# A change to a kernel

A Trainium2 kernel in raw Bass. Each change is traced through the code before it is run; then its result is given, and at the end why.

## The inputs

From the reference program:

~~~python
D_MODEL = 1024
BATCH = 1
SEQ = 256
DEPTH = 1
D_MIX = D_MODEL
D_CONF = D_MIX // 4
D_ATT = D_MIX // 4
D_SC = D_MIX // 4
D_POOL = D_MIX - D_CONF - D_ATT - D_SC
HEAD_DIM = 64
N_ATT_HEADS = D_ATT // HEAD_DIM
CONF_KERNEL = 31
SC_KERNEL = 3
POOL_WINDOWS = (2, 4, 8, 16)
N_POOL_GROUPS = len(POOL_WINDOWS)
POOL_GROUP_DIM = D_POOL // N_POOL_GROUPS
D_FF = 4 * D_MODEL
D_PLE = 256
Q_BLOCK = 128
EPS = 1e-6
SPLITS = (2 * D_CONF, D_ATT, D_ATT, D_ATT, N_ATT_HEADS, D_SC, D_SC, D_SC, D_POOL)
D_IN = sum(SPLITS)
SPLIT_IDX = tuple(int(s) for s in np.cumsum(SPLITS)[:-1])
DEPTH_2 = 2
N_EVEN = (DEPTH_2 + 1) // 2
N_ODD = DEPTH_2 // 2
ROPE_THETA = 10000.0
MLA_HEADS = 8
MLA_Q_LORA = 384
MLA_KV_LORA = 256
MLA_NOPE = 64
MLA_ROPE = 32
MLA_V = 64
DIFF_HEADS = 4
DIFF_HD = 64
DIFF_V = 2 * DIFF_HD
A_IN = MLA_Q_LORA + MLA_KV_LORA + MLA_ROPE + 2 * DIFF_HEADS * 2 * DIFF_HD + DIFF_HEADS * DIFF_V
A_MIX = MLA_HEADS * MLA_V + DIFF_HEADS * DIFF_V
SSM_HEADS = 8
def setup_inputs(seed=0):
    out = dict(first_inputs(seed))
    for name, value in second_inputs(seed + 1).items():
        if name != "x":
            out[name + "_2"] = value
    return out
def setup_inputs(seed=0):
    import zlib
    import numpy as np
    out = dict(_drawn_inputs(seed))
    spreads = {}
    factors = {'b_forget': 8.0,
     'conf_ln_g': 2.872,
     'conf_ln_b': 7.677,
     'pool_scale': 2.773,
     'g_ple_pre': 5.235,
     'a_q_norm_2': 8.0,
     'a_kv_norm_2': 8.0,
     'a_lq1_2': 5.757,
     'a_lk1_2': 200.0,
     'a_subln_2': 9.11,
     's_conv_b_2': 6.762,
     's_d_2': 200.0,
     's_norm_2': 39.65,
     'h_g_norm_2': 72.714,
     'h_lower_bound_2': 8.0,
     'norm_ffn_2': 5.936,
     'a_lq2_2': 5.433,
     'a_lk2_2': 4.901,
     's_dt_bias_2': 8.0,
     's_a_log_2': 8.0}
    for name, (base, spread) in spreads.items():
        noise = np.random.default_rng([zlib.crc32(name.encode()), seed]).standard_normal(out[name].shape)
        drawn = base * np.exp(spread * noise) if base else spread * noise
        out[name] = jnp.asarray(drawn.astype(out[name].dtype))
    for name, factor in factors.items():
        out[name] = (out[name] * factor).astype(out[name].dtype)
    return out
~~~

## The kernel

This version passes the check below. Parts that the changes do not touch are left out, as marked.

~~~python
from contextlib import ExitStack
import numpy as np
import concourse.bass as bass
from concourse import mybir
ALU = mybir.AluOpType
ACT = mybir.ActivationFunctionType
F32 = mybir.dt.float32
F32R = mybir.dt.float32r
BF16 = mybir.dt.bfloat16
I32 = mybir.dt.int32
AX = mybir.AxisListType.X
EPS = 1e-6
# ... lines 13 to 15 left out
NW = 4
SCN = 11136
# ... lines 18 to 58 left out
    def up(self, name, *step):
        s, by = STEPS_OF.get(name, name), 16 if name.startswith("dma") else 1
        n = self.now.get(s, 0) + by
        self.now[s] = n
        assert self.value.setdefault((name, step), n) == n, (name, step)
        return self.semaphore(s), by
    def at(self, name, *step):
        return self.semaphore(STEPS_OF.get(name, name)), self.value[name, step] if self.filled else 1
# ... lines 67 to 74 left out
HALF = (slice(0, 512), slice(512, 1024))
def tokens(tb):
    return slice(128 * tb, 128 * tb + 128)
def program(nc, D, out):
    with ExitStack() as ctx:
        def sb(name, shape, dt=F32):
            return ctx.enter_context(nc.sbuf_tensor(name, shape, dt))
# ... lines 82 to 87 left out
        up, at = tally.up, tally.at
        ps = [ctx.enter_context(nc.psum_tensor(f"ps{i}", [128, 512], F32)) for i in range(8)]
        cst = sb("cst", [128, C_N])
        prm = sb("prm", [128, P_N])
        rows = sb("rows", [128, 2, 1024])
        srow = sb("srow", [128, 264])
        h = sb("h", [128, 2, 1024])
        xf = sb("xf", [128, 8, 256])
        xhl = sb("xhl", [128, 8, 2, 256], F32R)
        xh, xl = (xhl[:, :, i, :] for i in range(2))
        hs = sb("hs", [128, 2, 1024])
# ... lines 99 to 106 stand in the diff
        fh_f, fl_f = (nc.alloc_sbuf_tensor_at(f"fs{i}", [128, 1536], F32, offset=at_f + 6144 * i) for i in range(2))
        f6, l6 = (y[:, :, :].rearrange("p a (k n) -> p (a k) n", k=2) for y in (fh, fl))
        idb = sb("idb", [128, 128], BF16)
        mab = sb("mab", [128, 128], BF16)
        mtb = sb("mtb", [128, 128], BF16)
        st = sb("st", [128, 96])
        at_s = nc.sbuf_base
        SC = sb("SC", [128, SCN])
# ... lines 115 to 119 left out
        class Scratch:
            def __init__(self):
                self.at = 0
            def __call__(self, *dims):
                n = int(np.prod(dims))
                v = SC[:, self.at:self.at + n]
# ... lines 126 to 143 left out
        vs = sc(2, 256)
# ... lines 145 to 147 left out
        pv = sc(2, 256)
# ... lines 149 to 205 left out
        slots = []
# ... lines 207 to 216 left out
        SEG = {"a": 0, "b": 256, "q": 512, "k": 768, "v": 1024, "h": 1284, "sb": 1540, "c": 1796, "p": 2052}
        S = {}
        for n in ("a", "b", "q", "k", "v", "p", "h", "c", "sb"):
            S[n] = cols(w_in, SEG[n], 256)
        S["out"] = {i: krows(D["w_out"], 2 * i, 2) for i in (3, 2, 1, 0)}
        def mlp_slots(n, ups, down):
            got = [[] for _ in range(n)]
            for j in range(n + 3):
                if j < n:
                    got[j] += [cols(w, 256 * j, 256) for w in ups]
# ... lines 227 to 229 left out
        UP, DOWN = {}, {}
# ... lines 231 to 247 left out
        S["hq"] = [cols(sw, 1544 + 256 * i, 256) for i in range(2)]
        S["hg"] = [kcols(sw, 4 * i, 4, 3080, 512) for i in range(2)]
        S["sout"] = {i: krows(D["s_w_out_2"], 2 * i, 2) for i in (0, 1, 2, 3)}
        UP["f1"], DOWN["f1"] = mlp_slots(11, [D["ffn_gate_1"], D["ffn_up_1"]], D["ffn_down_1"])
        def halves_ready(i):
            return at("dve_lo", i)
# ... lines 254 to 262 stand in the diff
        ACC = {1: ((6, 0), (7, 2)), 2: ((6, 0), (3, 1)), 3: ((7, 2), (3, 1)), 4: ((4, 2), (7, 3)), 5: ((7, 1), (0, 2)),
               6: ((5, 2), (7, 1)), 7: ((7, 6), (0, 2))}
        TURN = {0: ((0, 1), (2, 3)), 1: ((4, 5), (6, 0)), 2: ((7, 2), (4, 5)), 3: ((6, 0), (6, 0)), 4: ((1, 0), (4, 2)),
                5: ((6, 5), (6, 5)), 6: ((6, 0), (5, 2))}
        LAST = {1: S["out"][0], 2: DOWN["ff"][15], 3: S["gate"][3], 4: S["aout"][1], 5: DOWN["f0"][10], 6: S["sout"][3],
                7: DOWN["f1"][10]}
        def sums_ready(n, tb, half):
            return at("pe_slot", LAST[n]) if (tb, half) == (1, 1) else at("pe_sums", n, tb, half)
        HEADS = {"ff": 4, "f0": 2, "f1": 2}
        HEAD = {"ff": ((3, 1), (4, 5)), "f0": ((6, 5), (1, 0)), "f1": ((3, 4), (6, 0))}
        RING = {"ff": ((7, 2), (4, 5)), "f0": ((3, 4), (6, 5)), "f1": ((1, 5), (3, 4))}
        NORM = {"ff": 1, "f0": 4, "f1": 6}
        def steps(i):
            if i >= 8:
                return ("logits", "exp", "scale", "turn", "mix")
            return ("logits", "exp", "scale") + (("sub", "turn", "mix", "norm", "back") if i % 2 else ())
# ... lines 279 to 289 left out
        def tensor(e):
            def mm(o, a, b, start, stop):
                return e.matmul(o, a, b, start=start, stop=stop, skip_group_check=True)
# ... lines 293 to 296 left out
            def turn(o, x):
                return e.transpose(o, x, C(C_ID))
            def weight(i):
                return [y.rearrange("p (k n) -> p k n", k=slots[i][1]) for y in (high_of(i), low_of(i))]
            def feat(i, o):
                wH, wL = weight(i)
                kt, nt = slots[i][1], slots[i][2] // 128
                e.wait_ge(*at("act_high", i))
                for t in range(nt):
                    c, y = slice(128 * t, 128 * t + 128), o[:, 256 * t:256 * t + 256]
                    for x in (xh, xl):
                        for k in range(kt):
                            mm(y, wH[:, k, c], x[:, k, :], x is xh and k == 0, False)
                    if t == 0:
                        e.wait_ge(*halves_ready(i))
                    for k in range(kt):
                        d = mm(y, wL[:, k, c], xh[:, k, :], False, k == kt - 1)
                d.then_inc(*up("pe_slot", i))
            def feat_parts(i, banks):
                wH, wL = weight(i)
                kt = slots[i][1]
                e.wait_ge(*at("act_high", i))
                for t in range(2):
                    c = slice(128 * t, 128 * t + 128)
                    for k in range(kt):
                        mm(ps[banks[t]][:, :], wH[:, k, c], xhl[:, k, :, :], k == 0, False)
                    if t == 0:
                        e.wait_ge(*halves_ready(i))
                    for k in range(kt):
                        d = mm(ps[banks[t]][:, 0:256], wL[:, k, c], xh[:, k, :], False, k == kt - 1)
                d.then_inc(*up("pe_slot", i))
            def tok(i, outs, tb, k0=0, first=True, final=True, x=(xh, xl), x_low=None):
                wH, wL = weight(i)
                kt, s = slots[i][1], tokens(tb)
                if tb == 0:
                    e.wait_ge(*at("act_high", i))
                for o, c in outs:
                    for k in range(kt):
                        mm(o, x[0][:, k0 + k, s], wH[:, k, c], first and k == 0, False)
                if x_low:
                    e.wait_ge(*x_low)
                for o, c in outs:
                    for k in range(kt):
                        mm(o, x[1][:, k0 + k, s], wH[:, k, c], False, False)
                if tb == 0:
                    e.wait_ge(*halves_ready(i))
                for o, c in outs:
                    for k in range(kt):
# ... lines 345 to 350 stand in the diff
            def norm_turn(n, tb):
                for c in range(2):
                    e.wait_ge(*(at("act_hs", n, c) if (n, tb) == (0, 1) or (n, tb, c) == (3, 1, 1) else at("dve_hs", n, tb, c)))
                    for k in range(4):
                        d = turn(ps[TURN[n][tb][c]][:, 128 * k:128 * k + 128],
                                 hs[:, tb, 512 * c + 128 * k:512 * c + 128 * k + 128])
                    d.then_inc(*up("pe_turned", n, tb, c))
            def project(n, sl, i, tb, order, x_low=None):
                tok(sl[i], sums(n, tb), tb, 2 * i, i == order[0], False, x_low=x_low)
            def project_half(n, sl, i, tb, half, x_low=None):
                s, c, o = tokens(tb), HALF[half], ps[ACC[n][tb][half]][:, :]
                wH, wL = weight(sl[i])
                if (tb, half) == (0, 0):
                    e.wait_ge(*at("act_high", sl[i]))
                for k in range(2):
                    mm(o, xh[:, 2 * i + k, s], wH[:, k, c], False, False)
                if x_low:
                    e.wait_ge(*x_low)
                for k in range(2):
                    mm(o, xl[:, 2 * i + k, s], wH[:, k, c], False, False)
                if (tb, half) == (0, 0):
                    e.wait_ge(*halves_ready(sl[i]))
                for k in range(2):
                    d = mm(o, xh[:, 2 * i + k, s], wL[:, k, c], False, k == 1)
                d.then_inc(*(up("pe_slot", sl[i]) if (tb, half) == (1, 1) else up("pe_sums", n, tb, half)))
            def project_end(n, sl, tb, half, order, x_low=None):
                s, c, o = tokens(tb), HALF[half], ps[ACC[n][tb][half]][:, :]
                for i in order[2:]:
                    wH, wL = weight(sl[i])
                    if (tb, half) == (0, 0):
                        e.wait_ge(*at("act_high", sl[i]))
                    for x in (xh, xl):
                        if x is xl and i == order[2] and x_low:
                            e.wait_ge(*x_low)
                        for k in range(2):
                            mm(o, x[:, 2 * i + k, s], wH[:, k, c], False, False)
                    if (tb, half) == (0, 0):
                        e.wait_ge(*halves_ready(sl[i]))
                    for k in range(2):
                        d = mm(o, xh[:, 2 * i + k, s], wL[:, k, c], False, i == order[3] and k == 1)
                    if (tb, half) == (1, 1):
                        d.then_inc(*up("pe_slot", sl[i]))
                if (tb, half) != (1, 1):
                    d.then_inc(*up("pe_sums", n, tb, half))
            def logits(o, q_, k_, extra=None):
                for q, (lo, n) in enumerate(((0, 128), (128, 256))):
                    c = slice(128 * q, 128 * q + 128)
# ... lines 398 to 402 left out
            def turn_map(o, p):
                for j in range(3):
                    d = turn(o[:, 128 * j:128 * j + 128], p[:, 128 * j:128 * j + 128])
                return d
            def first_mixer():
# ... lines 408 to 413 left out
                norm_turn(0, 0)
                warm(2)
                norm_turn(0, 1)
                warm(5)
                e.wait_ge(*at("act_xh", 0, 1, 1))
                wH, wL = weight(S["a"])
                for n, (w, x) in enumerate(((wH, xh), (wH, xl), (wL, xh))):
                    for t in range(2):
                        if n == 0:
                            e.wait_ge(*(at("act_high", 0) if t else at("act_first_high")))
                        elif n == 2:
                            e.wait_ge(*(halves_ready(S["a"]) if t else at("dve_first_low")))
                        elif t == 0:
                            e.wait_ge(*at("dve_xl", 0, 1, 1))
                        for k in range(8):
                            d = mm(ps[(4, 2)[t]][:, 0:256], w[:, k, 128 * t:128 * t + 128], x[:, k, :], n == 0 and k == 0,
                                   n == 2 and k == 7)
                d.then_inc(*up("pe_slot", S["a"]))
                feat(S["b"], ps[5])
                e.wait_ge(*at("dma_wf", 1))
                for k in range(8):
                    d = mm(ps[6][0:36, 0:256], wf[:, k, :], xf[:, k, :], k == 0, k == 7)
# ... lines 436 to 446 stand in the diff
                for t in range(2):
                    o = ps[(5, 4)[t]]
                    if t == 1:
                        e.wait_ge(*at("dve_glu", 0))
                    for i in range(2):
                        for tb in range(2):
                            d = mm(o[:, 256 * i:256 * i + 256], pv[:, tb, 128 * t:128 * t + 128], band[:, 2 * t + i, tb, :],
# ... lines 454 to 462 left out
                def forget_mix(i):
                    o, p, c = ps[(1, 3, 5, 1)[i]], PTf[:, i % 3, :], slice(128 * (i // 2), 128 * (i // 2) + 128)
                    e.wait_ge(*at("act_forget_turned", i))
                    mm(o[:, 0:128], vs[:, 0, c], p[:, 0:128], True, True)
                    mm(o[:, 128:256], vs[:, 0, c], p[:, 128:256], True, False)
                    mm(o[:, 128:256], vs[:, 1, c], p[:, 256:384], False, True).then_inc(*up("pe_forget_mixed", i))
# ... lines 469 to 505 left out
                feat(S["sb"], ps[3])
# ... lines 507 to 536 left out
                project(1, sl, 2, 1, order)
                e.wait_ge(*at("dve_mix_low", 1, 1))
                project(1, sl, 1, 1, order)
                e.wait_ge(*at("dve_mix_low", 0, 1))
                norm_turn(1, 0)
                project_half(1, sl, 0, 1, 0)
                project_half(1, sl, 0, 1, 1)
# ... lines 544 to 559 stand in the diff
                    tok(down[j], [(ps[ACC[s_next][tb][c]][:, :], HALF[c]) for c in halves], tb, 0, j == 0, False, x)
                def down_end(tb, half):
                    for j in range(n - 3, n):
                        wH, wL = weight(down[j])
                        if (tb, half) == (0, 0):
                            e.wait_ge(*halves_ready(down[j]))
                            e.wait_ge(*at("dve_hidden_low", l, j))
                        for k in range(2):
                            c = slice(256 * k + 128 * tb, 256 * k + 128 * tb + 128)
                            d = mm3(ps[ACC[s_next][tb][half]][:, :], fh[:, j % 3, c], fl[:, j % 3, c], wH[:, k, HALF[half]],
                                    wL[:, k, HALF[half]], False, j == n - 1 and k == 1)
                        if (tb, half) == (1, 1):
                            d.then_inc(*up("pe_slot", down[j]))
                    if (tb, half) != (1, 1):
                        d.then_inc(*up("pe_sums", s_next, tb, half))
                def down_end_blocks():
                    for j in range(n - 3, n):
                        wH, wL = weight(down[j])
                        if gated and j == n - 2:
                            norm_turn(s_next, 0)
                        for half in range(2):
                            for k in range(2):
                                c = slice(256 * k + 128, 256 * k + 256)
                                d = mm3(ps[ACC[s_next][1][half]][:, :], fh[:, j % 3, c], fl[:, j % 3, c], wH[:, k, HALF[half]],
                                        wL[:, k, HALF[half]], False, j == n - 1 and k == 1)
                            if (j, half) == (n - 1, 0):
                                d.then_inc(*up("pe_sums", s_next, 1, 0))
# ... lines 587 to 608 stand in the diff
                    e.wait_ge(*at("dve_head", l, 1, 0))
                    head_turn(1, 0, 4, 7)
                    down_block(0, 0, (1,))
                    e.wait_ge(*at("dve_head", l, 1, 1))
                    head_turn(1, 4, 2, 2)
                    head_turn(0, 6, 2, 4)
                    head_turn(1, 6, 2, 5)
                    e.wait_ge(*at("dve_head_low", l, 1, 0))
                    down_block(0, 1)
                for j in range(head, n):
                    if gated:
                        if j > head:
# ... lines 621 to 627 stand in the diff
                    else:
                        if j < head + 2:
                            e.wait_ge(*at("dve_head_low", l, *((1, 4), (1, 6))[j - head]))
                        else:
# ... lines 632 to 638 stand in the diff
                            e.wait_ge(*at("dve_hidden_low", l, j - 3))
                        elif gated:
                            e.wait_ge(*at("dve_head_low", l, 1, 0))
                        else:
                            e.wait_ge(*at("dve_head_low", l, 1, 4 if j - 3 < 3 else 6))
                        down_block(j - 3, 0)
                        down_block(j - 3, 1)
                for half in range(2):
                    down_end(0, half)
                if l != "f1":
# ... lines 649 to 652 left out
            def gate():
                bank, order = ((4, 5), (6, 0)), (0, 1, 2, 3)
                e.wait_ge(*at("dve_p_low"))
                d = tok(S["proj"], [(ps[bank[0][c]][:, :], HALF[c]) for c in range(2)], 0, x=phl)
                d.then_inc(*up("pe_proj"))
                norm_turn(2, 0)
                tok(S["proj"], [(ps[bank[1][c]][:, :], HALF[c]) for c in range(2)], 1, x=phl)
                e.wait_ge(*at("act_xh", 2, 0, 1))
                for i in order[:3]:
                    project(3, S["gate"], i, 0, order, at("dve_xl", 2, 0, 1) if i == order[0] else None)
                e.wait_ge(*at("act_embed", 0, 1))
                norm_turn(2, 1)
# ... lines 665 to 667 left out
                for i in order[:3]:
                    project(3, S["gate"], i, 1, order, at("dve_xl", 2, 1, 1) if i == order[0] else None)
                project_half(3, S["gate"], 3, 1, 0)
                e.wait_ge(*at("act_embed", 1, 1))
                norm_turn(3, 0)
                project_half(3, S["gate"], 3, 1, 1)
            def wide(n, names, banks):
                todo = [(name, i) for name in names for i in range(2)]
                e.wait_ge(*at("act_xh", n, 0, 1))
                for tb in range(2):
                    for name, i in todo:
# ... lines 679 to 682 left out
                        d = tok(S[name][i], [(ps[banks[name][tb]][:, :], slice(0, 512))], tb, 4 * i, i == 0, i == 1,
                                x_low=at("dve_xl", n, tb, 1) if (name, i) == todo[0] else None)
# ... lines 685 to 688 left out
            def attention():
# ... lines 690 to 772 left out
                def map_back(i):
# ... lines 774 to 781 left out
                    for tb in range(2):
                        turn(ps[BACK_BANK[i][tb]][:, 0:128], on[:, i // 2 % 2, 128 * tb:128 * tb + 128]).then_inc(
# ... lines 784 to 807 left out
                wH, wL = weight(S["ukv"])
                e.wait_ge(*at("dve_latent_low", 1, 1))
                e.wait_ge(*halves_ready(S["ukv"]))
# ... lines 811 to 819 left out
                d.then_inc(*up("pe_slot", S["ukv"]))
# ... lines 821 to 862 left out
            def recurrent():
# ... lines 864 to 931 left out
                def gated(tb):
# ... lines 933 to 1013 left out
        def scalar(e):
# ... lines 1015 to 1023 left out
            def highs(upto):
                while high[0] <= min(upto, len(slots) - 1):
                    i = high[0]
                    e.wait_ge(*at(f"dma_raw{i % NRAW}", i))
                    if i >= NW:
                        e.wait_ge(*at("pe_slot", i - NW))
                    e.activation(high_of(i), raw_of(i), ACT.Copy).then_inc(*up("act_high", i))
                    high[0] += 1
            def norm_high(n, tb):
                for c in range(2):
                    e.wait_ge(*at("dve_xf", n, tb, c))
                    e.activation(xh[:, 4 * c:4 * c + 4, tokens(tb)], xf[:, 4 * c:4 * c + 4, tokens(tb)], ACT.Copy).then_inc(
                        *up("act_xh", n, tb, c))
            def part_high(t0, t1, tb, step):
                e.activation(xh[:, t0:t1, tokens(tb)], xf[:, t0:t1, tokens(tb)], ACT.Copy).then_inc(*up("act_part_high", *step))
# ... lines 1039 to 1074 left out
            def first_mixer():
# ... lines 1076 to 1083 left out
                for t in range(2):
                    x, y = (z.rearrange("p (k n) -> p k n", k=8)[:, :, 128 * t:128 * t + 128] for z in (raw_of(0), high_of(0)))
                    e.activation(y, x, ACT.Copy).then_inc(*(up("act_high", 0) if t else up("act_first_high")))
# ... lines 1087 to 1090 left out
                for i, (o, c) in enumerate(((idb, C_ID), (mab, C_MA), (mtb, C_MT))):
                    e.activation(o[:, :], C(c), ACT.Copy).then_inc(*up("act_masks", i))
                e.wait_ge(*at("pe_slot", S["b"]))
# ... lines 1094 to 1099 left out
                R = slice(0, 36)
# ... lines 1101 to 1105 left out
                e.wait_ge(*at("pe_slot", S["q"]))
                for i in range(2):
                    r = slice(64 * i, 64 * i + 64)
                    e.activation(qm.rearrange("p (t i) n -> p t i n", i=2)[r, :, i, :],
                                 ps[7][r, :].rearrange("p (t n) -> p t n", t=2), ACT.Copy, scale=0.125).then_inc(*up("act_q", i))
                taps(10, 12)
# ... lines 1112 to 1122 stand in the diff
                e.activation(hsb, ps[3][:, :], ACT.Copy).then_inc(*up("act_short_h"))
                highs(9)
                taps(17, 19)
                for t in range(2):
                    e.wait_ge(*at("pe_band", t))
                    for i in range(2):
                        r = slice(64 * i, 64 * i + 64)
                        e.activation(dT[r, t, :], ps[(5, 4)[t]][r, 256 * i:256 * i + 256], ACT.Copy).then_inc(
# ... lines 1131 to 1137 left out
                def forget_turned(i):
# ... lines 1139 to 1141 left out
                    e.activation(PTf[:, i % 3, :], ps[(4, 5, 5, 4)[i]][:, 0:384], ACT.Copy).then_inc(*up("act_forget_turned", i))
                def forget_out(i):
                    r = slice(64 * (i % 2), 64 * (i % 2) + 64)
                    e.wait_ge(*at("pe_forget_mixed", i))
                    e.activation(xf[r, 2 + i // 2, :], ps[(1, 3, 5, 1)[i]][r, 0:256], ACT.Copy).then_inc(
# ... lines 1147 to 1173 left out
                e.wait_ge(*at("pe_slot", S["sb"]))
# ... lines 1175 to 1191 left out
                for t in range(2):
                    e.activation(csq[:, t, :], cacc[:, t, :], ACT.Silu, scale=P("ln_g", t), bias=P("ln_b", t)).then_inc(
# ... lines 1194 to 1200 left out
                e.activation(xf[:, 0:2, :], ps[3][:, :].rearrange("p (t n) -> p t n", t=2), ACT.Copy).then_inc(
# ... lines 1202 to 1210 left out
                highs(UP["ff"][2][0])
                post_squares(1, 1)
                highs(UP["ff"][3][0])
                norm_squares(1, 1)
            def ffn(l):
                ups, down, n, gated = UP[l], DOWN[l], len(DOWN[l]), l != "ff"
# ... lines 1217 to 1225 stand in the diff
                                 ACT.Copy).then_inc(*up("act_head_high", l, tb, t0))
                norm_high(s, 1)
                head_block(0)
                if gated:
                    highs(ups[0][1] + 3)
                    head_turned(0, 0, 4, 7)
                    highs(ups[1][1] + 3)
                else:
                    head_turned(0, 0, 4, 7)
                    head_turned(0, 4, 2, 2)
                    highs(ups[3][0] + 3)
                head_block(1)
                if gated:
                    highs(ups[2][1] + 3)
                    head_turned(1, 0, 4, 2)
                else:
# ... lines 1242 to 1244 left out
                    e.wait_ge(*at("pe_slot", down[0]))
                    head_turned(0, 6, 2, 4)
                    head_turned(1, 6, 2, 5)
                for j in range(head, n):
                    if j > head or not gated:
                        highs((down[j - 3] if j >= 3 else ups[j][-1]) + 3)
                    e.wait_ge(*at("dve_sum", l, j, 0, 1))
                    if j >= head + 2:
                        e.wait_ge(*at("dve_hidden", l, j - 2))
                    e.activation(rb[:, j % 2, :], (gsum if gated else usum)[:, j % 2, :],
                                 ACT.Silu if gated else ACT.Relu).then_inc(*up("act_hidden", l, j))
                    e.wait_ge(*at("dve_hidden", l, j))
                    if j >= 3:
                        e.wait_ge(*at("pe_slot", down[j - 3]))
                    e.activation(fh[:, j % 3, :], fb[:, j % 2, :], ACT.Copy).then_inc(*up("act_hidden_high", l, j))
                    if l == "ff" and j == n - 4:
                        e.wait_ge(*at("dma_pT"))
                        e.activation(phl[0][:, :, :], pT, ACT.Copy).then_inc(*up("act_p_high"))
                highs(down[n - 1] + 1)
            def gate():
                def embed(tb):
                    e.wait_ge(*(at("pe_slot", S["proj"]) if tb else at("pe_proj")))
                    for c in range(2):
                        e.activation(e0[:, tb, HALF[c]], ps[((4, 5), (6, 0))[tb][c]][:, :], ACT.Copy).then_inc(
# ... lines 1269 to 1296 left out
            def attention():
# ... lines 1298 to 1300 left out
                for j in range(2):
                    for tb in range(2):
                        s, v = tokens(tb), ps[((3, 7), (1, 2))[j][tb]][:, :].rearrange("p (k n) -> p k n", k=4)
                        e.wait_ge(*at("pe_roped", j, tb))
                        if j == 0:
                            for i in range(2):
                                r = slice(64 * i, 64 * i + 64)
                                e.activation(dqm.rearrange("p (k i) n -> p k i n", i=2)[r, :, i, s], v[r], ACT.Copy).then_inc(
                                    *up("act_dq", tb, i))
                        else:
                            e.activation(dkT[:, :, s], v, ACT.Copy).then_inc(*up("act_dk", tb))
# ... lines 1312 to 1314 left out
                e.wait_ge(*at("pe_slot", S["lat"][3]))
                for tb in range(2):
                    for c in range(2):
                        e.activation(lat[:, tb, 336 * c:336 * c + 336], ps[((4, 5), (6, 0))[tb][c]][:, 0:336], ACT.Copy).then_inc(
# ... lines 1319 to 1332 left out
                def map_turned(i):
# ... lines 1334 to 1342 left out
                    e.activation(o, ps[TURN_BANK[i]][:, 0:384], ACT.Copy).then_inc(*up("act_map_turned", i))
                def map_out(i):
# ... lines 1345 to 1352 left out
                    else:
                        r = slice(64 * (i % 2), 64 * (i % 2) + 64)
                        e.activation(xf[r, (i - 8) // 2, :], o[r, 0:256], ACT.Copy).then_inc(*up("act_latent_out", i))
# ... lines 1356 to 1362 left out
                e.wait_ge(*at("pe_slot", S["dv"][0]))
# ... lines 1364 to 1367 left out
                e.wait_ge(*at("pe_slot", S["dv"][1]))
                for tb in range(2):
                    e.activation(dvs[:, tb, :], ps[(3, 1)[tb]][:, :], ACT.Copy).then_inc(*up("act_dv", tb))
# ... lines 1371 to 1376 left out
                for i in range(2):
                    e.wait_ge(*at("pe_slot", S["uq"][i]))
                    e.wait_ge(*at("pe_latent_turned", 1, 1))
                    e.wait_ge(*at("dve_rope_read", "k", 1))
                    for tb in range(2):
                        v = ps[((7, 5), (6, 3))[tb][i]][:, 0:384].rearrange("p (a b) -> p a b", a=4)
                        o = qf[:, tb, 384 * i:384 * i + 384].rearrange("p (a b) -> p a b", a=4)
                        e.activation(o[:, :, 0:64], v[:, :, 0:64], ACT.Copy).then_inc(*up("act_q_latent", i, tb))
# ... lines 1385 to 1387 left out
                e.wait_ge(*at("pe_slot", S["ukv"]))
                for tb in range(2):
                    kv = kf[:, tb, :].rearrange("p (a b) -> p a b", a=8)
                    e.activation(kv[:, :, 0:64], ps[(7, 6)[tb]][:, :].rearrange("p (a b) -> p a b", a=8), ACT.Copy).then_inc(
                        *up("act_k_latent", tb))
                    e.activation(vm[:, tb, :], ps[(4, 5)[tb]][:, :], ACT.Copy).then_inc(*up("act_v_latent", tb))
                tick(6, do)
                for c in range(2):
                    for j, o in enumerate((qT, kT2)):
                        for tb in range(2):
                            e.wait_ge(*at("pe_qk_turned", j, tb, c))
                            e.activation(o[0:96, 4 * c:4 * c + 4, tokens(tb)],
                                         ps[((0, 7), (4, 6))[tb][j]][0:96, :].rearrange("p (k n) -> p k n", k=4),
                                         ACT.Copy).then_inc(*up("act_qk_turned", j, tb, c))
# ... lines 1402 to 1432 left out
            def between():
# ... lines 1434 to 1439 left out
            def recurrent():
# ... lines 1441 to 1444 left out
                def z_silu(tb):
                    e.wait_ge(*(at("pe_slot", S["z"][1]) if tb else at("pe_wide", "z")))
                    e.activation(sz[:, tb, :], ps[(3, 4)[tb]][:, :], ACT.Silu).then_inc(*up("act_z", tb))
                def hi_copy(tb):
                    e.wait_ge(*(at("pe_slot", S["hi"][1]) if tb else at("pe_wide", "hi")))
                    e.activation(hiv[:, tb, :], ps[(7, 1)[tb]][:, :], ACT.Copy).then_inc(*up("act_hi", tb))
# ... lines 1451 to 1460 left out
                for i in range(2):
                    v = ps[3 + i][:, :].rearrange("p (t n) -> p t n", t=2)
                    e.wait_ge(*at("pe_slot", S["hf"][i]))
# ... lines 1464 to 1468 left out
                def conv_silu(i):
                    for t in (2 * i, 2 * i + 1):
                        e.wait_ge(*at("dve_conv", t))
                        e.activation(xb[:, t, :], xb[:, t, :], ACT.Silu, bias=P("cb", t)).then_inc(*up("act_xb", t))
                for i in range(4):
                    e.wait_ge(*at("pe_slot", S["xbc"][i]))
                    e.activation(xf[:, 2 * i:2 * i + 2, :], ps[XBC_BANK[i]][:, :].rearrange("p (t n) -> p t n", t=2),
                                 ACT.Copy).then_inc(*up("act_xbc", i))
# ... lines 1477 to 1480 left out
                def queries(i):
                    e.wait_ge(*at("pe_slot", S["hq"][i]))
                    e.activation(hq[:, 2 * i:2 * i + 2, :], ps[(6, 0)[i]][:, :].rearrange("p (t n) -> p t n", t=2),
                                 ACT.Silu).then_inc(*up("act_hq", i))
# ... lines 1485 to 1503 left out
                e.activation(ST2, ps[7][:, :].rearrange("p (h n) -> p h n", h=4), ACT.Copy).then_inc(*up("act_between"))
# ... lines 1505 to 1520 left out
                for tb in range(2):
                    e.wait_ge(*(at("pe_slot", S["hg"][1]) if tb else at("pe_hg")))
                    e.activation(shg[:, tb, :], ps[(2, 5)[tb]][:, :], ACT.Silu).then_inc(*up("act_silu", tb))
# ... lines 1524 to 1557 left out
        def vector(e):
            low = [0]
            def lows(upto):
                while low[0] <= min(upto, len(slots) - 1):
                    i = low[0]
                    e.wait_ge(*at("act_high", i))
                    e.tensor_tensor(low_of(i), raw_of(i), high_of(i).bitcast(F32), ALU.subtract).then_inc(*up("dve_lo", i))
                    low[0] += 1
            def low_half(i, half):
# ... lines 1567 to 1569 left out
                if half == 0:
                    e.wait_ge(*at("act_high", i))
# ... lines 1572 to 1600 left out
            def norm_columns_low(n, tb):
                for c in range(2):
                    e.wait_ge(*at("act_xh", n, tb, c))
                    low_part(4 * c, 4 * c + 4, tb).then_inc(*up("dve_xl", n, tb, c))
# ... lines 1605 to 1648 left out
            def first_mixer():
# ... lines 1650 to 1665 left out
                for t in range(2):
                    x, y, z = (z.rearrange("p (k n) -> p k n", k=8)[:, :, 128 * t:128 * t + 128]
                               for z in (raw_of(0), high_of(0), low_of(0)))
                    e.wait_ge(*(at("act_high", 0) if t else at("act_first_high")))
# ... lines 1670 to 1716 left out
                def mix_low(i):
                    t0 = {3: 6, 2: 4, 0: 0, 1: 2}[i]
                    for tb in range(2):
                        e.wait_ge(*at("act_part_high", 1, i, tb))
                        low_part(t0, t0 + 2, tb).then_inc(*up("dve_mix_low", i, tb))
# ... lines 1722 to 1734 left out
                e.wait_ge(*at("pe_slot", S["c"]))
# ... lines 1736 to 1749 left out
                e.wait_ge(*at("pe_slot", S["sb"]))
# ... lines 1751 to 1777 left out
                lows(UP["ff"][2][0])
                norm_rows(1, 1)
                lows(UP["ff"][3][0])
            def ffn(l):
                ups, down, n, gated = UP[l], DOWN[l], len(DOWN[l]), l != "ff"
                head, s = HEADS[l], NORM[l]
# ... lines 1784 to 1792 stand in the diff
                            e.scalar_tensor_tensor(SC[:, f + 512 * k:f + 512 * k + 512], ps[HEAD[l][tb][k]][:, :], 0.0,
                                                   SC[:, r + 512 * k:r + 512 * k + 512], ALU.max, ALU.mult).then_inc(
                                *up("dve_head", l, tb, k))
                def head_turned(tb, t0, m, b):
                    s = tokens(tb)
                    e.wait_ge(*at("act_head_high", l, tb, t0))
                    e.tensor_tensor(l6[:, t0 % 6:t0 % 6 + m, s], ps[b][:, 0:128 * m].rearrange("p (k n) -> p k n", k=m),
                                    f6[:, t0 % 6:t0 % 6 + m, s].bitcast(F32), ALU.subtract).then_inc(
                        *up("dve_head_low", l, tb, t0))
                def add_parts(j, which, x, banks):
                    e.wait_ge(*at("pe_slot", ups[j][which]))
# ... lines 1804 to 1807 left out
                head_block(0)
                if gated:
                    lows(ups[0][1] + 3)
                    head_turned(0, 0, 4, 7)
                    lows(ups[1][1] + 3)
                    head_block(1)
                    lows(ups[2][1] + 2)
                    add_parts(head, 0, gsum, RING[l][0])
                    lows(ups[2][1] + 3)
                    head_turned(1, 0, 4, 2)
                    add_parts(head, 1, usum, RING[l][1])
                else:
                    head_turned(0, 0, 4, 7)
                    head_turned(0, 4, 2, 2)
                    lows(ups[3][0] + 2)
                    head_block(1)
                    lows(ups[3][0] + 3)
# ... lines 1825 to 1829 left out
                for j in range(head, n):
# ... lines 1831 to 1879 left out
            def attention():
# ... lines 1881 to 1898 left out
                for tb in range(2):
                    for j, n in enumerate(("dq", "dk")):
                        e.wait_ge(*(at("pe_slot", S[n][1]) if tb else at("pe_wide", n)))
# ... lines 1902 to 2014 left out
                def mix_low(i):
                    t0 = (0, 2, 4, 6)[i]
                    for tb in range(2):
                        e.wait_ge(*at("act_part_high", 4, i, tb))
                        low_part(t0, t0 + 2, tb).then_inc(*up("dve_mix2_low", i, tb))
# ... lines 2020 to 2045 left out
            def between():
# ... lines 2047 to 2057 left out
            def recurrent():
# ... lines 2059 to 2183 left out
                def gated_mean(tb):
# ... lines 2185 to 2188 left out
                    e.tensor_scalar(st[:, 28 + 4 * tb:32 + 4 * tb], st[:, 20 + 4 * tb:24 + 4 * tb], 1.0 / 128, EPS, ALU.mult,
                                    ALU.add).then_inc(*up("dve_mean", "gated", tb))
                def gated_out(tb):
                    e.wait_ge(*at("pool_rstd", "gated", tb))
# ... lines 2193 to 2280 left out
        def gpsimd(e):
# ... lines 2282 to 2298 left out
            e.wait_ge(*at("act_high", 3))
# ... lines 2300 to 2365 left out
        def sync(e):
            for tb in range(2):
                e.dma_start(h[:, tb, :], D["x"][tokens(tb), :]).then_inc(*up(f"dma_h{tb}"))
            e.dma_start(prm[:, :], D["prm"]).then_inc(*up("dma_prm"))
            e.dma_start(cst[:, 0:128], D["cst"][:, 0:128]).then_inc(*up("dma_ident"))
            for i, (src, kt, n) in enumerate(slots):
                if i >= NRAW:
                    e.wait_ge(*halves_ready(i - NRAW))
                e.dma_start(raw_of(i).rearrange("p (k n) -> p k n", k=kt), src).then_inc(*up(f"dma_raw{i % NRAW}", i))
            for tb in range(2):
                for c in range(2):
                    e.wait_ge(*(at("act_out", tb) if c else at("dve_out", tb)))
                    e.dma_start(out[tokens(tb), HALF[c]], hs[:, tb, HALF[c]]).then_inc(*up("dma_out", tb, c))
# ... lines 2379 to 2409 left out
    for dim, at in ((32, 0), (64, 32)):
        inv = (f(1) / np.power(f(10000.0), np.arange(0, dim, 2, dtype=f) / f(dim))).astype(f)
        ang = (pos[:, None] * inv[None, :]).astype(f)
        for tb in range(2):
# ... lines 2414 to 2477 left out
~~~

## The check

Each version is built for the chip and then run in the instruction-level simulator with its race detector on. The run must end, and the outputs must be finite and agree with the reference within bounds. A version can fail by a data race, a semaphore race, a deadlock, NaN or inf, wrong values, a read of memory that it has not written, or a refusal by the build. The simulator fills memory that was never written with NaN and refuses most reads of bytes that still belong to an earlier tile. The race detector takes semaphore waits and drains, with what follows from them, as order. Queue order serves between TensorE's matmuls and transposes, except in the row-tile case below; on another engine it does not order a compute instruction's write after an earlier compute instruction's read, whatever the distance. It also counts as data races, when nothing orders them, two engines on one PSUM bank and 32-partition quadrant, reads included; two matmuls from different row tiles of one tiling mode into one bank and quadrant; and two Pool instructions in which different Q7 cores both read or both write the same 16 partitions, the cores being counted from each operand's start partition. A wait on an engine's compute instruction covers its earlier compute instructions. Most reads of SBUF or PSUM bytes last written under another tensor's name are refused, padding included.

## Change 1, to the kernel above

~~~diff
--- before.py
+++ after.py
@@ -99,8 +99,7 @@
         hsf = hs[:, :, :].rearrange("p a b -> p (a b)")
         junk = sb("junk", [128, 1024])
         raw = [sb(f"raw{i}", [128, 2048]) for i in range(NRAW)]
-        wh = [sb(f"wh{i}", [128, 2048], F32R) for i in range(NW)]
-        wl = [sb(f"wl{i}", [128, 2048], F32R) for i in range(NW)]
+        wh, wl = (sb(n, [128, NW, 2048], F32R) for n in ("wh", "wl"))
         at_f = nc.sbuf_base
         fh = sb("fh", [128, 3, 512], F32R)
         fl = sb("fl", [128, 3, 512], F32R)
@@ -254,9 +253,14 @@
         def raw_of(i):
             return raw[i % NRAW][:, 0:slots[i][1] * slots[i][2]]
         def high_of(i):
-            return wh[i % NW][:, 0:slots[i][1] * slots[i][2]]
+            return wh[:, i % NW, 0:slots[i][1] * slots[i][2]]
         def low_of(i):
-            return wl[i % NW][:, 0:slots[i][1] * slots[i][2]]
+            return wl[:, i % NW, 0:slots[i][1] * slots[i][2]]
+        def turned_pair(i):
+            return i % NW == NW - 1
+        def place(i, j):
+            k = (j - i) ^ turned_pair(i)
+            return slice(256 * k, 256 * k + 256)
         GAIN = [P(n, 0, 8) for n in ("g_mix_pre", "g_mlp_pre", "g_ple_pre", "nm0", "nf0", "nm1", "nf1")]
         ROW = {1: rows[:, 0, :], 2: rows[:, 1, :], 3: rows[:, 0, :]}
         ROW_READY = {1: ("dma_row0", 0), 2: ("dma_row1", 0), 3: ("dma_row0", 1)}
@@ -345,6 +349,42 @@
                         d = mm(o, x[0][:, k0 + k, s], wL[:, k, c], False, final and k == kt - 1)
                 if tb == 1:
                     d.then_inc(*up("pe_slot", i))
+                return d
+            def tok_pair(i, bank, tb, early=False, x_low=None, between=(None, None)):
+                p, o, s = i % NW, ps[bank], tokens(tb)
+                wH, wL = ((y[:, 0::NW - 1, :] if turned_pair(i) else y[:, p:p + 2, :]).rearrange("p a (k n) -> p k a n", k=8)
+                          for y in (wh, wl))
+                both = o[:, :].rearrange("p (a n) -> p a n", a=2)
+                if tb == 0:
+                    e.wait_ge(*at("act_high", i))
+                if early:
+                    for j in (i, i + 1):
+                        if j > i:
+                            e.wait_ge(*at("act_high", j))
+                        for k in range(8):
+                            mm(o[:, place(i, j)], xh[:, k, s], weight(j)[0][:, k, :], j == i and k == 0, False)
+                else:
+                    if tb == 0:
+                        e.wait_ge(*at("act_high", i + 1))
+                    for k in range(8):
+                        mm(both, xh[:, k, s], wH[:, k, :, :], k == 0, False)
+                if between[0]:
+                    between[0]()
+                if x_low:
+                    e.wait_ge(*x_low)
+                for k in range(8):
+                    mm(both, xl[:, k, s], wH[:, k, :, :], False, False)
+                if between[1]:
+                    between[1]()
+                if tb == 0:
+                    e.wait_ge(*halves_ready(i))
+                    e.wait_ge(*halves_ready(i + 1))
+                for k in range(8 - tb):
+                    d = mm(both, xh[:, k, s], wL[:, k, :, :], False, k == 7)
+                if tb == 1:
+                    for j in (i, i + 1):
+                        d = mm(o[:, place(i, j)], xh[:, 7, s], weight(j)[1][:, 7, :], False, True)
+                        d.then_inc(*up("pe_slot", j))
                 return d
             def sums(n, tb):
                 return [(ps[ACC[n][tb][c]][:, :], HALF[c]) for c in range(2)]
@@ -436,11 +476,9 @@
                 d.then_inc(*up("pe_forget"))
                 feat(S["q"], ps[7])
                 feat(S["k"], ps[0])
-                for tb in range(2):
-                    tok(S["v"], [(ps[1][:, 256 * tb:256 * tb + 256], slice(0, 256))], tb)
+                tok_pair(S["v"], 1, 0)
                 e.wait_ge(*at("dve_glu", 1))
-                for tb in range(2):
-                    tok(S["p"], [(ps[2][:, 256 * tb:256 * tb + 256], slice(0, 256))], tb)
+                tok_pair(S["v"], 2, 1)
                 feat(S["h"], ps[3])
                 e.wait_ge(*at("dma_band"))
                 e.wait_ge(*at("act_pool_v"))
@@ -544,16 +582,20 @@
             def ffn(l):
                 ups, down, n, gated = UP[l], DOWN[l], len(DOWN[l]), l != "ff"
                 head, s = HEADS[l], NORM[l]
-                def head_block(tb, j, k):
-                    b, c = (HEAD[l][tb][k], j) if gated else (HEAD[l][tb][j // 2], j % 2)
-                    d = tok(ups[j][k], [(ps[b][:, 256 * c:256 * c + 256], slice(0, 256))], tb,
-                            x_low=at("dve_xl", s, tb, 1) if (j, k) == (0, 0) else None)
-                    if tb == 0 and (j, k) == (head - 1, len(ups[j]) - 1):
+                def head_pair(tb, c):
+                    turning = lambda: norm_turn(s, 1)
+                    d = tok_pair(ups[c][0] if gated else ups[2 * c][0], HEAD[l][tb][c], tb, (tb, c) == (0, 0),
+                                 at("dve_xl", s, tb, 1) if c == 0 else None,
+                                 ((turning, None) if l == "f1" else (None, turning)) if (tb, c) == (0, 1) else (None, None))
+                    if (tb, c) == (0, 1):
                         d.then_inc(*up("pe_head", l))
                 def head_turn(tb, t0, m, b):
-                    f = SC[:, 9088 + 1024 * tb:9088 + 1024 * tb + 256 * head]
                     for k in range(m):
-                        d = turn(ps[b][:, 128 * k:128 * k + 128], f[:, 128 * (t0 + k):128 * (t0 + k) + 128])
+                        j, f = (t0 + k) // 2, 9088 + 1024 * tb + 128 * (t0 + k)
+                        if not gated:
+                            i = ups[j - j % 2][0]
+                            f = 9088 + 1024 * tb + 512 * (j // 2) + place(i, ups[j][0]).start + 128 * ((t0 + k) % 2)
+                        d = turn(ps[b][:, 128 * k:128 * k + 128], SC[:, f:f + 128])
                     d.then_inc(*up("pe_head_turned", l, tb, t0))
                 def down_block(j, tb, halves=(0, 1)):
                     x = [y[:, j % 3, :].rearrange("p (k n) -> p k n", k=2) for y in (fh, fl)]
@@ -587,22 +629,15 @@
                         d.then_inc(*up("pe_slot", down[j]))
                 s_next = s + 1
                 e.wait_ge(*at("act_xh", s, 0, 1))
-                for j in range(head):
-                    for k in range(len(ups[j])):
-                        if (j, k) == (head - 1, len(ups[j]) - 1):
-                            norm_turn(s, 1)
-                        head_block(0, j, k)
+                head_pair(0, 0)
+                head_pair(0, 1)
                 e.wait_ge(*at("act_xh", s, 1, 1))
-                for j in range(head):
-                    for k in range(len(ups[j])):
-                        head_block(1, j, k)
-                    if j == 0 and gated:
-                        e.wait_ge(*at("dve_head", l, 0, 0))
-                        head_turn(0, 0, 4, 7)
-                    elif j == 0:
-                        e.wait_ge(*at("dve_head", l, 0, 1))
-                        head_turn(0, 0, 4, 7)
-                        head_turn(0, 4, 2, 2)
+                head_pair(1, 0)
+                e.wait_ge(*at("dve_head", l, 0, 1))
+                head_turn(0, 0, 4, 7)
+                if not gated:
+                    head_turn(0, 4, 2, 2)
+                head_pair(1, 1)
                 if not gated:
                     e.wait_ge(*at("dve_head_low", l, 0, 4))
                     down_block(0, 0, (0,))
@@ -621,7 +656,7 @@
                             e.wait_ge(*at("dve_sum", l, j - 1, 0, 1))
                         feat_parts(ups[j][0], RING[l][0])
                         if j == head:
-                            e.wait_ge(*at("dve_head", l, 0, 0))
+                            e.wait_ge(*at("dve_head", l, 0, 1))
                         else:
                             e.wait_ge(*at("dve_sum", l, j - 1, 1, 1))
                         feat_parts(ups[j][1], RING[l][1])
@@ -632,7 +667,7 @@
                             e.wait_ge(*at("dve_sum", l, j - 2, 0, 1))
                         feat_parts(ups[j][0], RING[l][(j - head) % 2])
                     if gated and j == head:
-                        e.wait_ge(*at("dve_head", l, 1, 0))
+                        e.wait_ge(*at("dve_head", l, 1, 1))
                         head_turn(1, 0, 4, 2)
                     if j >= 3:
                         if j - 3 >= head:
@@ -1112,11 +1147,15 @@
                 e.wait_ge(*at("pe_slot", S["k"]))
                 e.activation(kT, ps[0][:, :].rearrange("p (t n) -> p t n", t=2), ACT.Copy).then_inc(*up("act_k"))
                 highs(7)
-                e.wait_ge(*at("pe_slot", S["v"]))
-                e.activation(vs, ps[1][:, :].rearrange("p (t n) -> p t n", t=2), ACT.Copy).then_inc(*up("act_v"))
+                e.wait_ge(*at("pe_slot", S["p"]))
+                for tb in range(2):
+                    d = e.activation(vs[:, tb, :], ps[1 + tb][:, place(S["v"], S["v"])], ACT.Copy)
+                d.then_inc(*up("act_v"))
                 taps(12, 14)
                 e.wait_ge(*at("pe_slot", S["p"]))
-                e.activation(pv, ps[2][:, :].rearrange("p (t n) -> p t n", t=2), ACT.Copy).then_inc(*up("act_pool_v"))
+                for tb in range(2):
+                    d = e.activation(pv[:, tb, :], ps[1 + tb][:, place(S["v"], S["p"])], ACT.Copy)
+                d.then_inc(*up("act_pool_v"))
                 highs(8)
                 taps(14, 17)
                 e.wait_ge(*at("pe_slot", S["h"]))
@@ -1217,9 +1256,12 @@
                 head, s = HEADS[l], NORM[l]
                 def head_block(tb):
                     e.wait_ge(*(at("pe_slot", ups[head - 1][-1]) if tb else at("pe_head", l)))
-                    for k in range(1 if gated else 2):
-                        e.activation(SC[:, 7040 + 1024 * tb + 512 * k:7040 + 1024 * tb + 512 * k + 512],
-                                     ps[HEAD[l][tb][k]][:, :], ACT.Silu if gated else ACT.Relu).then_inc(*up("act_head", l, tb, k))
+                    for c in range(2):
+                        n, x = 512, ps[HEAD[l][tb][c]][:, :]
+                        if gated:
+                            n, x = 256, x[:, place(ups[c][0], ups[c][0])]
+                        r = 7040 + 1024 * tb + n * c
+                        e.activation(SC[:, r:r + n], x, ACT.Silu if gated else ACT.Relu).then_inc(*up("act_head", l, tb, c))
                 def head_turned(tb, t0, m, b):
                     e.wait_ge(*at("pe_head_turned", l, tb, t0))
                     e.activation(f6[:, t0 % 6:t0 % 6 + m, tokens(tb)], ps[b][:, 0:128 * m].rearrange("p (k n) -> p k n", k=m),
@@ -1784,9 +1826,11 @@
                 def head_block(tb):
                     f, r = 9088 + 1024 * tb, 7040 + 1024 * tb
                     if gated:
-                        e.wait_ge(*at("act_head", l, tb, 0))
-                        e.tensor_tensor(SC[:, f:f + 512], ps[HEAD[l][tb][1]][:, :], SC[:, r:r + 512], ALU.mult).then_inc(
-                            *up("dve_head", l, tb, 0))
+                        for c in range(2):
+                            e.wait_ge(*at("act_head", l, tb, c))
+                            e.tensor_tensor(SC[:, f + 256 * c:f + 256 * c + 256],
+                                            ps[HEAD[l][tb][c]][:, place(ups[c][0], ups[c][1])],
+                                            SC[:, r + 256 * c:r + 256 * c + 256], ALU.mult).then_inc(*up("dve_head", l, tb, c))
                     else:
                         for k in range(2):
                             e.wait_ge(*at("act_head", l, tb, k))
~~~

### Trace

1. The hunks.
- H1: `wh`, `wl` become single tensors [128, 4, 2048] F32R.
- H2: `high_of`, `low_of` index them; new `turned_pair`, `place`.
- H3: new `tok_pair`, two adjacent slots into one bank; increments `pe_slot`.
- H4: TensorE `first_mixer`: v and p as one pair, tb 0 into ps[1], tb 1 into ps[2].
- H5: `head_pair` replaces `head_block`; `head_turn` gets new SC offsets.
- H6: new order of heads, waits on `dve_head`, turns into banks 7 and 2.
- H7, H8: two gated `dve_head` waits move from index 0 to 1.
- H9: ScalarE copies `vs`, `pv` out of ps[1], ps[2].
- H10: ScalarE `head_block`, two activations, `act_head`.
- H11: VectorE gated `head_block`, two products, `dve_head`.

2. H1, H2. Each tensor is 4 × 2048 × 4 = 32768 bytes per partition, the same total as before. `fh` still follows at `at_f`. All writers go through `high_of`/`low_of`, so the bytes are written under the names `wh`, `wl`.

3. Slot numbers, from the creation order in the printed lines (the body of `cols` is left out): a=0, b=1, q=2, k=3, v=4, p=5, h=6, c=7, sb=8, out 9 to 12. `mlp_slots` appends the ups for j=0,1,2 first. For "ff", ups[0..2] = 13, 14, 15; the down appends are left out, but the printed `highs(ups[3][0] + 3)` and `down[j - 3] ... + 3` put ups[3] before down[0], so 16. Pairs: (4,5) at places 0,1; (13,14) at 1,2; (15,16) at 3,0, the turned case. Gated pairs are (gate j, up j), adjacent by `got[j] += [cols(w...) for w in ups]`.

4. H3, layout. For i=15, `y[:, 0::3, :]` gives places 0 and 3, so a=0 is slot 16 and a=1 is slot 15. `place(15,15)` = 0^True = 1, columns 256:512; `place(15,16)` = 0. These agree. The moving operand is [128, 2, 256], 512 columns, with an outer step of 2048 or 6144 elements inside the partition's row, below the 16-bit limit. The output [128, 2, 256] is contiguous in one bank.

5. H3, accumulation. In the `early` path only the first matmul (j == i, k == 0) has start. By the Trainium skill, "PSUM — Partial Sum Buffer", start clears the written-bits of the whole bank on the written quadrants. The j=i+1 group at k=0 therefore overwrites, and it uses disjoint columns, as that idiom requires. For tb=1 the `wL` pass runs k=0..6 jointly and k=7 per slot, so all 8 terms land. For tb=0 `d` is the k=7 matmul carrying `pe_head`. `pe_slot` for i fires after the last read of both halves of slot i, since matmuls complete in program order.

6. H4, H9, deadlock? Slot 5 is now needed together with slot 4. `act_high` 5 needs `pe_slot` 1 (b), long past; where ScalarE issues `highs(5)` and VectorE `lows(5)` is left out. `highs(7)` stands after the wait on `pe_slot` k and needs only slot 3. `highs(8)` needs slot 4, given before p. No printed cycle.

7. H4, H9, banks. ps[2] is still first written behind `dve_glu` 1. ScalarE reads both banks after `pe_slot` p, the last write to either. The band matmuls wait on `act_pool_v`, which follows the last read of ps[1] and ps[2] and covers the `vs` copies. Every later TensorE write to ps[1] follows that wait. `vs[:, tb]` takes columns 0:256 and `pv[:, tb]` 256:512, matching `place(4,4)` and `place(4,5)`. Sound.

8. H5, offsets for "ff". Bank c holds pair c, so f-region column 512c + place. For t=4 (j=2): i=15, offset 512 + 256 + 0; for t=6 (j=3): 512 + 0. Both follow step 4. Gated: `f + 256 * c` holds j=c, and tile t reads 128t. Correct.

9. H6 for "ff". `head_turn(0,0,4,7)` and `(0,4,2,2)` now come after `head_pair(1,0)` (bank 4), behind the same `dve_head` (0,1) wait. ScalarE's `highs(ups[3][0]+3)` = slot 19 needs `pe_slot` 15, given in `head_pair(1,1)`, which waits on nothing from ScalarE at tb=1. ScalarE's earlier `highs(UP["ff"][3][0])` = 16 needs slot 12, before the pairs. The pass `between[1]` puts `norm_turn(1,1)` into banks 6, 0 while bank 1 accumulates; different banks.

10. H5 for "f1": is bank 4 free? TURN[6][0] = (6,0) and TURN[6][1] = (5,2) do not touch HEAD (3,4). `norm_turn(6,1)` overwrites ACC[6][0] banks 5, 2 behind its `dve_hs` waits, as before. Bank 4's first write came at `head_block(0,0,1)` before, behind `dve_xl` (6,0,1); it still follows that wait in `head_pair(0,0)`. For "f0", bank 5 (TURN[4][0], read for `xf`) is likewise written after `act_xh` (4,0,1).

11. H10, H11, gated heads. Before, ScalarE read bank HEAD[0] and VectorE read bank HEAD[1]. Now both read each bank. ScalarE c=0 reads bank A, then c=1 reads bank B. VectorE c=0 waits `act_head` (tb,0) and reads A while ScalarE is on B; c=1 waits (tb,1) and reads B. Does anyone else use A then? For f0 tb=0, A=6, B=5; ScalarE's next PSUM read is bank 7 behind `pe_head_turned`, itself behind `dve_head` (0,1). TensorE is on banks 1, 7, 0. For tb=1, A=1, B=0; TensorE goes on to RING (3,4). For f1 tb=0, banks 3, 4 with TensorE on 6, then 7 and 0; tb=1, banks 6, 0 with TensorE on (1,5). The wait on `act_head` also carries TensorE's completion. Each product has one PSUM input. No collision.

12. H7, H8. RING[l][1] is (6,5) for f0 and (3,4) for f1, the tb=0 head banks; the write waits `dve_head` (0,1), the last read of B, which covers A. `head_turn(1,0,4,2)` reads 512 columns behind `dve_head` (1,1). The down projections into ACC[5] (7,1),(0,2) and ACC[7] (7,6),(0,2) follow that wait, so tb=1 head banks are free.

13. Gated slot flow, ups = u..u+5. ScalarE's `highs(u+4)` needs `pe_slot` u, given in `head_pair(1,0)`. `head_turned(0,0)` follows the turn. `highs(u+6)` needs u+2, given in `head_pair(1,1)` with u+3. `head_block(1)` waits `pe_slot` u+3. VectorE's `lows(u+4)` comes after its `head_block(0)`, so `dve_head` (0,1) is not held up. `head_pair(0,1)` needs highs and lows up to u+3, as the old tb=0 loop did before `pe_head`; for f1 `norm_turn` now precedes the `halves_ready` waits, which only eases VectorE's order. Removed waits `act_high`, `halves_ready`, `dve_xl` all reappear in `tok_pair`. Semaphore values come from the tally, and each waited key has an increment.

14. Weighing. No fault follows from the printed lines. The riskiest new access is the VectorE read of a head bank that ScalarE also reads, closed by `e.wait_ge(*at("act_head", l, tb, c))`. The remaining doubt is the unprinted placement of `highs(5)` and `lows(5)`, which could give a deadlock. The version is expected to pass.

Verdict before the run: it passes the check (chance of passing: 77 in 100).

### Result

The version passed the check. It also gave the right result on a Trainium2 chip.

## Why change 1 passed

A near version failed with a data race:

~~~text
PsumBankConflict: PSUM bank conflict (core 0): Activation READ(ps2) and the earlier PE WRITE(ps2) both use PSUM bank 2, partitions 0-31, and nothing orders them: the earlier instruction is PE instruction #278 and engine Activation is only synchronized with PE instructions through #277.
Prior Instruction I-671 :  PE Matmult out=[dt.float32@ps2_set+256:[[512, 128], [1, 256]]] in=[dt.float32r@wl_set+3840:[[8192, 128], [1, 256]], dt.float32r@xhl_set+3712:[[4096, 128], [1, 128]]] start_tensor_calc=False stop_tensor_calc=True tile_size=(128, 128) tile_position=(0, 0)  update:S[pe_slot]++1
[cut]
~~~

From that version to this one:

~~~diff
--- before.py
+++ after.py
@@ -1148,5 +1148,5 @@
                 e.activation(kT, ps[0][:, :].rearrange("p (t n) -> p t n", t=2), ACT.Copy).then_inc(*up("act_k"))
                 highs(7)
-                e.wait_ge(*at("pe_slot", S["v"]))
+                e.wait_ge(*at("pe_slot", S["p"]))
                 for tb in range(2):
                     d = e.activation(vs[:, tb, :], ps[1 + tb][:, place(S["v"], S["v"])], ACT.Copy)
~~~

The exposed spot is bank 2 in `first_mixer`. With `tok_pair(S["v"], 2, 1)`, slots v and p share `ps[2]`, and for tb=1 the last pass ends with one matmul per slot: `mm(o[:, place(i, j)], xh[:, 7, s], weight(j)[1][:, 7, :], False, True)`, each followed by `up("pe_slot", j)`. The increment for v therefore fires one matmul before p's final write to columns 256:512 of the same bank.

The near version waited on `at("pe_slot", S["v"])` before the `vs` copies. Its message shows exactly that gap: ScalarE is synchronized through PE #277, and #278 (I-671) writes `ps2_set+256`, 256 columns, from `wl_set+3840`, which is 2048 + 7 × 256, place 1 and k=7, the low half of p. The `vs` copy reads columns 0:256, different bytes, but the Trainium skill, "PSUM — Partial Sum Buffer", states that two engines on one bank and quadrant collide even at disjoint columns, with an error status and wrong reads. Before the change, v had `ps[1]` to itself, so the wait on v was enough.

The passing version waits on `at("pe_slot", S["p"])`, the last write to either bank. The same page states that matmuls complete in program order, so that wait covers all earlier writes to `ps[1]` and `ps[2]`.

The trace in hindsight. Step 7 decided it: ScalarE reads both banks only after `pe_slot` p, the last write to either, which is the line the near version lacked. Step 14 named the shared gated head banks as the riskiest access instead; the near run points to bank 2. One statement in step 10 is false: it places bank 5 in `TURN[4][0]`, but the printed table gives `TURN[4][0]` = (1, 0), and `TURN[4][1]` = (4, 2) does not hold bank 5 either. The reason given there for bank 5 being free in "f0" does not stand as worded, though the wait on `act_xh` (4,0,1) that it names does stand before that write. Step 3 rested on left-out lines for the slot numbers; the message's `wl_set+3840` agrees with p at place 1. Steps 6 and 10 rested on unprinted `highs`, `lows` and `dve_hs` placement. The pass settles the deadlock doubt over `highs(5)` and `lows(5)`, and the turned pair layout of steps 4 and 8.

To carry over. When two matmul outputs are merged into one PSUM bank and quadrant and each keeps its own completion increment, check that every ScalarE or VectorE reader of that bank is ordered against the last matmul into the bank, directly or through another engine's wait, not only behind the one for the columns it reads.
